# MoE token gather for experts 1 to 7 moved from one-hot matmuls to an indirect DMA of token rows kept in DRAM, with PE transposes after it

A Trainium2 kernel in raw Bass, reviewed for correctness before it was run.

## The reference

~~~python
import jax, jax.numpy as jnp
from jax import lax
import numpy as np
D_MODEL = 1024
BATCH = 1
SEQ = 256
DEPTH = 2
CHUNK = 64
QBLOCK = 128
HG_HEADS = 4
HG_DK = 128
HG_DV = 128
HG_WIDTH = HG_HEADS * HG_DK
SA_HEADS = 8
SA_DH = 64
SA_WIDTH = SA_HEADS * SA_DH
SA_LATENT = 128
IDX_HEADS = 4
IDX_DIM = 64
TOPK_MAX = 256
SB_HEADS = 8
SB_DH = 64
SB_WIDTH = SB_HEADS * SB_DH
N_BRANCH = 3
BRANCH_WIDTH = 512
D_FF = 2816
N_EXPERTS = 8
TOP_K_EXPERTS = 2
D_FF_EXPERT = 2816
N_DENSE = (DEPTH + 1) // 2
N_MOE = DEPTH // 2
PLE_DIM = 256
EPS = 1e-6
IN_SPLITS = (HG_WIDTH, HG_WIDTH, HG_HEADS * HG_DV, HG_HEADS * HG_DV,
             SA_WIDTH, SA_LATENT, IDX_HEADS * IDX_DIM, IDX_DIM, IDX_HEADS,
             SB_WIDTH, SB_WIDTH, SB_WIDTH, N_BRANCH * D_MODEL)
IN_WIDTH = sum(IN_SPLITS)
kernel_name = "hybrid_hgrn2_dsa_stickbreak_moe_block"
F32 = jnp.float32
def rmsnorm(x, g):
    xf = x.astype(F32)
    y = xf * lax.rsqrt(jnp.mean(xf * xf, axis=-1, keepdims=True) + EPS)
    return (y * g.astype(F32)).astype(x.dtype)
def hgrn2_mixer(q_in, f_in, i_in, g_in, lb, onorm):
    B, S, _ = q_in.shape
    nC = S // CHUNK
    lbf = lb.astype(F32)
    fpre = f_in.astype(F32)
    q = jax.nn.silu(q_in.astype(F32))
    log_f = jnp.log(lbf + (1.0 - lbf) * jax.nn.sigmoid(fpre))
    k = (1.0 - lbf) * jax.nn.sigmoid(-fpre)
    v = i_in.astype(F32)
    def to_chunks(t, d):
        return t.reshape(B, nC, CHUNK, HG_HEADS, d).transpose(1, 0, 3, 2, 4)
    causal = jnp.tril(jnp.ones((CHUNK, CHUNK), dtype=bool))[None, None, :, :, None]
    def step(state, inp):
        qc, kc, vc, lfc = inp
        b = jnp.cumsum(lfc, axis=2)
        diff = b[:, :, :, None, :] - b[:, :, None, :, :]
        decay = jnp.exp(jnp.where(causal, diff, -jnp.inf))
        scores = jnp.einsum('bhtd,bhsd,bhtsd->bhts', qc, kc, decay)
        o = jnp.einsum('bhts,bhsv->bhtv', scores, vc) + \
            jnp.einsum('bhtd,bhdv->bhtv', qc * jnp.exp(b), state)
        b_last = b[:, :, -1:, :]
        state = jnp.exp(b_last[:, :, 0, :])[..., None] * state + \
            jnp.einsum('bhsd,bhsv->bhdv', kc * jnp.exp(b_last - b), vc)
        return state, o
    state0 = jnp.zeros((B, HG_HEADS, HG_DK, HG_DV), F32)
    _, o = lax.scan(step, state0, (to_chunks(q, HG_DK), to_chunks(k, HG_DK),
                                   to_chunks(v, HG_DV), to_chunks(log_f, HG_DK)))
    o = o.transpose(1, 0, 3, 2, 4).reshape(B, S, HG_HEADS, HG_DV)
    o = rmsnorm(o, onorm).reshape(B, S, HG_HEADS * HG_DV)
    o = o * jax.nn.silu(g_in.astype(F32))
    return o.astype(q_in.dtype)
def dsa_mixer(q_in, c_in, iq_in, ik_in, iw_in, cnorm, wk, wv):
    B, S, _ = q_in.shape
    nb = S // QBLOCK
    topk = min(TOPK_MAX, S // 4)
    c = rmsnorm(c_in, cnorm)
    k = c @ wk
    v = c @ wv
    q = q_in.reshape(B, S, SA_HEADS, SA_DH)
    iq = iq_in.reshape(B, S, IDX_HEADS, IDX_DIM)
    ik = ik_in.astype(F32)
    iw = iw_in * (IDX_HEADS ** -0.5)
    kchunk = jnp.arange(S) // CHUNK
    gather = jax.vmap(lambda t, idx: t[idx])
    def blocks(t):
        return t.reshape((B, nb, QBLOCK) + t.shape[2:]).swapaxes(0, 1)
    def attend(blk):
        qb, iqb, iwb, qchunk = blk
        isc = jnp.einsum('bthd,bsd->bths', iqb.astype(F32), ik)
        isc = jnp.einsum('bths,bth->bts', jax.nn.relu(isc), iwb.astype(F32))
        adm = kchunk[None, :] <= qchunk[:, None]
        isc = jnp.where(adm[None], isc, -jnp.inf)
        _, sel = lax.top_k(isc, topk)
        valid = kchunk[sel] <= qchunk[None, :, None]
        k_sel = gather(k, sel).astype(F32)
        v_sel = gather(v, sel).astype(F32)
        logits = jnp.einsum('bthd,btkd->bthk', qb.astype(F32), k_sel) * (SA_DH ** -0.5)
        logits = jnp.where(valid[:, :, None, :], logits, -jnp.inf)
        w = jax.nn.softmax(logits, axis=-1)
        return jnp.einsum('bthk,btkd->bthd', w, v_sel)
    qchunks = (jnp.arange(S) // CHUNK).reshape(nb, QBLOCK)
    o = lax.map(attend, (blocks(q), blocks(iq), blocks(iw), qchunks))
    o = o.swapaxes(0, 1).reshape(B, S, SA_WIDTH)
    return o.astype(q_in.dtype)
def stick_breaking_mixer(q_in, k_in, v_in):
    B, S, _ = q_in.shape
    q = q_in.reshape(B, S, SB_HEADS, SB_DH).astype(F32)
    k = k_in.reshape(B, S, SB_HEADS, SB_DH).astype(F32)
    v = v_in.reshape(B, S, SB_HEADS, SB_DH).astype(F32)
    scale = SB_DH ** -0.5
    outs = []
    for j in range(S // QBLOCK):
        start = j * QBLOCK
        end = start + QBLOCK
        z = jnp.einsum('bthd,bshd->bhts', q[:, start:end], k[:, :end]) * scale
        t_pos = start + jnp.arange(QBLOCK)
        s_pos = jnp.arange(end)
        strict = s_pos[None, :] < t_pos[:, None]
        log_keep = jnp.where(strict, jax.nn.log_sigmoid(-z), 0.0)
        after = lax.cumsum(log_keep, axis=3, reverse=True) - log_keep
        A = jnp.where(strict, jnp.exp(jax.nn.log_sigmoid(z) + after), 0.0)
        outs.append(jnp.einsum('bhts,bshd->bthd', A, v[:, :end]))
    o = jnp.concatenate(outs, axis=1).reshape(B, S, SB_WIDTH)
    return o.astype(q_in.dtype)
def swiglu(v, wg, wu, wd):
    return (jax.nn.silu(v @ wg) * (v @ wu)) @ wd
def moe_swiglu(v, router, wg, wu, wd):
    logits = (v @ router).astype(F32)
    top_val, top_idx = lax.top_k(logits, TOP_K_EXPERTS)
    top_w = jax.nn.softmax(top_val, axis=-1)
    combine = jnp.sum(jax.nn.one_hot(top_idx, N_EXPERTS, dtype=F32) * top_w[..., None], axis=-2)
    combine = combine.astype(v.dtype)
    y = jnp.zeros_like(v)
    for e in range(N_EXPERTS):
        y = y + combine[..., e:e + 1] * swiglu(v, wg[e], wu[e], wd[e])
    return y
def setup_inputs(seed: int = 0) -> dict:
    key = jax.random.key(seed)
    ks = jax.random.split(key, 24)
    D = D_MODEL
    def nrm(k, shape, fan_in):
        return jax.random.normal(k, shape, F32) * (fan_in ** -0.5)
    def gain(k, shape):
        return 1.0 + 0.02 * jax.random.normal(k, shape, F32)
    return {
        "x": jax.random.normal(ks[0], (BATCH, SEQ, D), F32),
        "p": jax.random.normal(ks[1], (DEPTH, BATCH, SEQ, PLE_DIM), F32),
        "lb_param": 0.1 * jax.random.normal(ks[2], (DEPTH, HG_WIDTH), F32),
        "norm_mix": gain(ks[3], (DEPTH, D)),
        "w_in": nrm(ks[4], (DEPTH, D, IN_WIDTH), D),
        "hg_onorm": gain(ks[5], (DEPTH, HG_DV)),
        "sa_cnorm": gain(ks[6], (DEPTH, SA_LATENT)),
        "sa_wk": nrm(ks[7], (DEPTH, SA_LATENT, SA_DH), SA_LATENT),
        "sa_wv": nrm(ks[8], (DEPTH, SA_LATENT, SA_DH), SA_LATENT),
        "w_branch": nrm(ks[9], (DEPTH, N_BRANCH, BRANCH_WIDTH, D), BRANCH_WIDTH),
        "w_out": nrm(ks[10], (DEPTH, D, D), D),
        "norm_ffn": gain(ks[11], (DEPTH, D)),
        "dense_wg": nrm(ks[12], (N_DENSE, D, D_FF), D),
        "dense_wu": nrm(ks[13], (N_DENSE, D, D_FF), D),
        "dense_wd": nrm(ks[14], (N_DENSE, D_FF, D), D_FF),
        "moe_router": nrm(ks[15], (N_MOE, D, N_EXPERTS), D),
        "moe_wg": nrm(ks[16], (N_MOE, N_EXPERTS, D, D_FF_EXPERT), D),
        "moe_wu": nrm(ks[17], (N_MOE, N_EXPERTS, D, D_FF_EXPERT), D),
        "moe_wd": nrm(ks[18], (N_MOE, N_EXPERTS, D_FF_EXPERT, D), D_FF_EXPERT),
        "norm_ple": gain(ks[19], (DEPTH, D)),
        "ple_gate": nrm(ks[20], (DEPTH, D, D), D),
        "ple_proj": nrm(ks[21], (DEPTH, PLE_DIM, D), PLE_DIM),
        "norm_final": gain(ks[22], (D,)),
    }
def reference(x, p, lb_param, norm_mix, w_in, hg_onorm, sa_cnorm, sa_wk, sa_wv, w_branch,
              w_out, norm_ffn, dense_wg, dense_wu, dense_wd, moe_router, moe_wg, moe_wu,
              moe_wd, norm_ple, ple_gate, ple_proj, norm_final):
    B, S, D = x.shape
    lb_sm = jax.nn.softmax(lb_param.astype(F32), axis=0)
    lb_all = jnp.cumsum(lb_sm, axis=0) - lb_sm[0:1]
    split_points = np.cumsum(np.array(IN_SPLITS))[:-1]
    h = x
    for i in range(DEPTH):
        u = rmsnorm(h, norm_mix[i])
        z = u @ w_in[i]
        (hq, hf, hi, hg, sq, sc, iq, ik, iw, bq, bk, bv, gz) = jnp.split(z, split_points, axis=-1)
        a = hgrn2_mixer(hq, hf, hi, hg, lb_all[i], hg_onorm[i])
        b = dsa_mixer(sq, sc, iq, ik, iw, sa_cnorm[i], sa_wk[i], sa_wv[i])
        c = stick_breaking_mixer(bq, bk, bv)
        branches = jnp.stack([a, b, c], axis=2)
        proj = jnp.einsum('bsnw,nwd->bsnd', branches, w_branch[i])
        gates = jax.nn.sigmoid(gz.astype(F32)).reshape(B, S, N_BRANCH, D).astype(proj.dtype)
        merged = jnp.sum(gates * proj, axis=2)
        h = h + merged @ w_out[i]
        v = rmsnorm(h, norm_ffn[i])
        if i % 2 == 0:
            j = i // 2
            h = h + swiglu(v, dense_wg[j], dense_wu[j], dense_wd[j])
        else:
            j = i // 2
            h = h + moe_swiglu(v, moe_router[j], moe_wg[j], moe_wu[j], moe_wd[j])
        ple_g = jax.nn.sigmoid((rmsnorm(h, norm_ple[i]) @ ple_gate[i]).astype(F32)).astype(h.dtype)
        h = h + ple_g * (p[i] @ ple_proj[i])
    return rmsnorm(h, norm_final)
_drawn_inputs = setup_inputs
def setup_inputs(seed=0):
    import zlib
    import numpy as np
    out = dict(_drawn_inputs(seed))
    spreads = {}
    factors = {'lb_param': 5.36,
     'hg_onorm': 3.237,
     'sa_cnorm': 3.633,
     'norm_ple': 6.096,
     'norm_final': 2.832}
    for name, (base, spread) in spreads.items():
        noise = np.random.default_rng([zlib.crc32(name.encode()), seed]).standard_normal(out[name].shape)
        drawn = base * np.exp(spread * noise) if base else spread * noise
        out[name] = __import__('jax').numpy.asarray(drawn.astype(out[name].dtype))
    for name, factor in factors.items():
        out[name] = (out[name] * factor).astype(out[name].dtype)
    return out
~~~

## The kernel before

This version passed the check below.

Parts that the change does not touch are left out, as marked.

~~~python
import concourse.bass as bass
from concourse import mybir
from contextlib import ExitStack
P = 128
SEQ, D = 256, 1024
DEPTH = 2
NT = SEQ // P
KC = D // P
WIDTH = 512
HG_H, SA_H, SB_H, DH, IDX_H = 4, 8, 8, 64, 4
TOPK = 64
FF = 2816
FS = 256
NS = FF // FS
NE = 8
Q = 32
NB = (3, 2, 3, 2, 3, 2, 3, 2)
CAPS = [Q * n for n in NB]
RANK = (7, 3, 0, 4, 1, 5, 2, 6)
PLE = 256
EPS = 1e-6
SCALE = DH ** -0.5
GRAN = 4 * 512
RAW = 4
WR = 3
REPLACED = -3.0e38
MASKED = -1.0e30
COLS = dict(bq=3012, bk=3524, bv=4036, sq=2048, sx=2560, hq=0, hf=512, hi=1024, hg=1536, gz=4548)
SLICES = [(COLS[n], 452 if n == "sx" else 512) for n in ("bq", "bk", "sx", "bv", "sq", "hq", "hf", "hi", "hg")]
BRANCHES = (2, 1, 0)
SLICES += [(COLS["gz"] + n * D + half * 512, 512) for n in BRANCHES for half in range(2)]
NZ = len(SLICES)
IN_ORDER = [(0, 0), (1, 0), (0, 1), (1, 1)] + [(s, q) for s in range(2, NZ) for q in range(2)]
SLICE_DONE = {g: s for g, (s, q) in enumerate(IN_ORDER) if q == 1}
PLE_ORDER = ["proj"] + [(half, q) for half in range(2) for q in range(2)]
T_BANKS = dict(mix=(2, 6), merged=(4, 6), ffn=(4, 6), moe=(4, 6), ple=(0, 4))
DOWN = (0, 4)
PROJ, GATE = (2, 6), (0, 4)
G_BR = 2 * NZ
G_OUT = G_BR + 6
G_FF = G_OUT + 4
# ... lines 42 to 44 left out
WIDTHS = (1024, 1024, 768)
MOE_ORDER = [(kind, 0, q) for kind in ("gate", "up") for q in range(4)]
# ... lines 47 to 51 left out
PER_E = len(MOE_ORDER)
PAIRS = len(WIDTHS)
N_MOE = NE * PER_E
N_ALL = M0 + N_MOE + 5
ARENA_SLOTS = 7
RING_SLOTS = 2 * WR
EXTRA = ("keys", "states", "split_hi", "split_lo")
FIRST_EXTRA = ARENA_SLOTS + RING_SLOTS
def pair_of(ring):
    return [ARENA_SLOTS + ring, ARENA_SLOTS + WR + ring]
FREED = [FIRST_EXTRA + i for i in range(len(EXTRA))] + [5, 6, 4]
# ... lines 63 to 65 left out
EARLY = {M0 - 4: 0, M0 - 3: 1}
TAIL = 8
PLE_SLOTS = range(ARENA_SLOTS)
LOADS = list(range(N_MOE - TAIL)) + [N_MOE + i for i in range(3)] + list(range(N_MOE - TAIL, N_MOE)) + [N_MOE + 3, N_MOE + 4]
# ... lines 70 to 80 left out
RING_DONE = N_MOE - TAIL
OVER_SLOT = [slot for slot in range(ARENA_SLOTS) if held[slot][-1] < N_MOE][0]
def build(nc, x, p, lb_param, norm_mix, w_in, hg_onorm, sa_cnorm, sa_wk, sa_wv, w_branch, w_out,
          norm_ffn, dense_wg, dense_wu, dense_wd, moe_router, moe_wg, moe_wu, moe_wd, norm_ple,
          ple_gate, ple_proj, norm_final, out):
    f32, f32r, i32, u32, u8 = (mybir.dt.float32, mybir.dt.float32r, mybir.dt.int32, mybir.dt.uint32,
                               mybir.dt.uint8)
    ALU, ACT, AX = mybir.AluOpType, mybir.ActivationFunctionType, mybir.AxisListType
    ctx = ExitStack()
    with ctx:
        def sb(name, cols, dt=f32):
            return ctx.enter_context(nc.sbuf_tensor(name, [P, cols], dt))
        def sem(name):
            return ctx.enter_context(nc.semaphore(name))
        h = sb("h", NT * D)
        expert_ring = sb("expert_ring", 2 * WR * GRAN)
        ring_at = nc.sbuf_base - 4 * 2 * WR * GRAN
        whi = nc.alloc_sbuf_tensor_at("whi", [P, WR * GRAN], f32r, offset=ring_at)
        wlo = nc.alloc_sbuf_tensor_at("wlo", [P, WR * GRAN], f32r, offset=ring_at + 4 * WR * GRAN)
        ahi, alo = sb("ahi", 5120, f32r), sb("alo", 5120, f32r)
        ffT_area = nc.alloc_sbuf_tensor_at("ffT_area", [P, 2 * D], f32, offset=nc.sbuf_base - 4 * 2 * 5120)
        split_area = [nc.alloc_sbuf_tensor_at(name, [P, GRAN], f32, offset=nc.sbuf_base - 4 * first)
                      for name, first in (("split_area_hi", 2 * 5120 - 2048), ("split_area_lo", 5120 - 2048))]
        ff_area = nc.alloc_sbuf_tensor_at("ff_area", [P, 2 * 768], f32, offset=nc.sbuf_base - 4 * 5120)
        ARENA = RAW * GRAN + 18688
        arena = sb("arena", ARENA)
        ident, later, ones = sb("ident", P), sb("later", P), sb("ones", P)
        cnorm, wk2, wv2 = sb("cnorm", P), sb("wk2", P), sb("wv2", P)
        slots_iota = sb("slots_iota", P)
        masks = sb("masks", 8 * P, u8)
        router = sb("router", KC * NE)
        lbp = sb("lbp", 2 * HG_H)
        lb, oml = sb("lb", 2 * HG_H), sb("oml", 2 * HG_H)
        lbt = sb("lbt", 4 * HG_H)
        neg_half = sb("neg_half", 8)
        small = sb("small", 111)
        gains = sb("gains", 6 * KC + DEPTH)
        psel = ahi[:, 4608:4864]
        biggest, spare, order = sb("biggest", 1, i32), sb("spare", 1), sb("expert_order", NE, u32)
        ps = ctx.enter_context(nc.psum_tensor("ps", [P, 8 * 512], f32))
        def bank(b, n=512, off=0):
            return ps[:, b * 512 + off:b * 512 + off + n]
        def raw(slot):
            if slot >= FIRST_EXTRA:
                where = EXTRA[slot - FIRST_EXTRA]
                if where == "keys":
                    return arena[:, T + 1024:T + 1024 + GRAN]
                if where == "states":
                    return arena[:, T + 3072:T + 3072 + GRAN]
# ... lines 130 to 133 left out
        WORK = RAW * GRAN
        ZHG = WORK + 6144
        T = ZHG + 4096
# ... lines 137 to 147 left out
        squares_out = wk(T + 5120, NT * D)
        def u_nat(t):
            return wk(ZHG + 1024 + t * D, D)
        def onorm(layer):
# ... lines 152 to 183 left out
        sb_sig, sb_masked = sem("sb_sig"), sem("sb_masked")
        c_squares, c_rstd, c_ready = sem("c_squares"), sem("c_rstd"), sem("c_ready")
        sa_relu, sa_neg_max, sa_exp = sem("sa_relu"), sem("sa_neg_max"), sem("sa_exp")
        hg_sig, hg_gsig, hg_gs, hg_x = sem("hg_sig"), sem("hg_gsig"), sem("hg_gs"), sem("hg_x")
        hg_ss, hg_rstd = sem("hg_ss"), sem("hg_rstd")
        d_silu, d_ff, d_tr, d_thi, d_tlo = (sem("dense_silu"), sem("dense_ff"), sem("dense_ffT"),
                                            sem("dense_ffT_hi"), sem("dense_ffT_lo"))
        pt_ready, pt_hi, pt_lo = sem("pT_ready"), sem("pT_hi"), sem("pT_lo")
        vt_act, vt_dve = sem("vT_act"), sem("vT_dve")
        v_nat = sem("v_natural")
        router_done, gap, gap_exp = sem("router_done"), sem("gap"), sem("gap_exp")
        sel_ready, pos_done, pos_ready, total_done = (sem("sel_ready"), sem("pos_done"), sem("pos_ready"),
                                                      sem("total_done"))
        last_combined, out_scaled = sem("last_combined"), [sem("out_scaled0"), sem("out_scaled1")]
        gate_tile0 = sem("gate_tile0")
        onehot, turned_out = sem("onehot"), sem("turned_places_out")
        gathered, x_act, x_dve = sem("gathered"), sem("x_out_act"), sem("x_out_dve")
        m_silu, m_ff, m_tr, m_fft = sem("moe_silu"), sem("moe_ff"), sem("moe_ffT_psum"), sem("moe_ffT")
        m_y, m_y_moved, order_ready = sem("moe_y"), sem("moe_y_moved"), sem("order_ready")
        spread, turned, combined, added = (sem("spread_places"), sem("places_turned"), sem("expert_combined"),
                                           sem("expert_added"))
        stored = sem("stored")
# ... lines 206 to 236 left out
        ORDER = [("up", 0, 0), ("up", 0, 1)]
        for j in range(1, NS):
            ORDER += [("up", j, 0), ("up", j, 1), ("down", j - 1, 0)]
        ORDER += [("down", NS - 1, 0)]
        def moe_granule(e, k):
            def rows_of(a, rows, cols):
                if isinstance(e, int):
                    return a[0, e, rows, cols]
                return a[0, bass.ds(e, 1), rows, cols].rearrange("e k f -> (e k) f")
            kind, j, q = MOE_ORDER[k]
            if kind == "down":
                return [(rows_of(moe_wd, slice(j * FS + i * P, j * FS + i * P + P), slice(0, D)), "wide", i) for i in range(2)]
            a, w = moe_wg if kind == "gate" else moe_wu, WIDTHS[j]
            return [(rows_of(a, slice((2 * q + c) * P, (2 * q + c + 1) * P), slice(j * D, j * D + w)), "cut", (c, w))
                    for c in range(2)]
        def ff_granule(k, part, wg, wu, down):
            kind, j, q = ORDER[k]
            if kind == "down":
# ... lines 255 to 269 left out
        AT = {4: [0], 5: [1, 2], 6: [3], 7: [4, 5], 8: [6, 7], 9: [8, 9], 10: [10], 11: [11], 12: [12], 13: [13], 14: [14],
              15: [15], 17: [16], 18: [17], 19: [18], 20: [19, 20]}
        AT.update({g: [g] for g in range(21, 33)})
        N_STEPS = 33
        LEVEL0 = 22
        AT_DVE = dict(AT)
        AT_DVE.update({16: [16], 17: [], 18: [17], 19: []})
        ACT_STEPS = [0, 4, 5, 6, 7, 8, 9, 10, 11, 12, 16, 17, 18, 19, 20, 21, 31, 32]
        DVE_STEPS = [0, 2, 3, 4, 7, 9, 10, 11, 14, 15, 16, 17, 19, 20, 21] + list(range(22, 33))
        def upto(steps, layer, i):
            return layer * len(steps) + sum(s <= i for s in steps)
        A_BR, A_OUT = NZ, NZ + 6
        ACT_OUT = list(range(NZ))
        DVE_OUT = [0, 1, 2, 3, 4, 6, 7, 8] + list(range(A_BR, A_OUT))
# ... lines 284 to 288 left out
        ISC, RELU = (WORK + 5120, WORK + 5248), (WORK + 5504, WORK + 1024)
        HQ, HK, HF, HS, HACC, HCROSS, HSG, HGS = (T, T + 1024, T + 2048, T + 3072, T + 4096, T + 5120, T + 5632,
                                                  T + 6656)
        HX = (ZHG, ZHG + 1024)
        PNAT = T + 7936
        SA_PARTS = [(8, 128, 0, 0), (4, 256, 1024, 8), (4, 256, 2048, 12)]
        DSIL, DFF = T, T + 512
# ... lines 296 to 303 left out
        LOGITS, COMB, SEL, POS = T, T + 32, T + 64, T + 96
        TOP, GAP = T + 128, T + 160
        VO, FFTO = T + 3072, T + 4096
        SIL, FFN_, CPN, CSB, Y = T + 256, T + 512, T + 768, T + 1024, T + 1536
        SPREAD, YM, TURNED = T + 256, T + 6656, T + 7680
        VT = T + 5120
        XG = T + 5120
        PT = (4096, 4096)
# ... lines 312 to 330 left out
        LAST_BANKS = (0, 1, 4, 5)
        KEYS, TOP_KEYS, SORTED, IS, PRODUCT, POS_R, ONE_R, TWO_R, SEL_R, COMB_R, CAP_R, CAP_E, COUNT = (
            0, 8, 16, 32, 96, 160, 176, 192, 208, 224, 240, 256, 264)
        def blocks(ap, m):
            return ap.rearrange("p (b two m) -> p b two m", two=2, m=m)
        def width_of(n):
# ... lines 337 to 366 left out
        def _(sp):
# ... lines 368 to 422 left out
            with overflow(sp):
                with sp.Fori(0, 2) as lap, sp.Fori(0, NE) as ex:
                    e = lap * NE + ex
                    with sp.Fori(0, NS) as j:
                        def over_up(a, _, q):
                            return a[0, bass.ds(ex, 1), q * 512:(q + 1) * 512, bass.ds(j * FS, FS)]\
                                .rearrange("e k f -> (e k) f")
                        def over_down(_):
                            return moe_wd[0, bass.ds(ex, 1), bass.ds(j * FS, FS), :].rearrange("e k f -> (e k) f")
                        for q in range(3):
                            sp.wait_ge(o_used, e * (3 * NS + 1) + j * 3 + q + 1)
                            for src, how, w in ff_granule((0, 1, 3 * NS - 1)[q], over_up, moe_wg, moe_wu, over_down):
                                sp.dma_start(place(OVER_SLOT, how, w), src).then_inc(o_landed, 16)
            for t in range(NT):
                sp.wait_ge(out_scaled[t], t + 1)
                sp.dma_start(out[0, t * P:(t + 1) * P, :], u_nat(t)).then_inc(stored, 16)
            sp.wait_ge(stored, 16 * NT)
        @block.gpsimd
        def _(pool):
            count = [0]
            def link(ins):
                count[0] += 1
                ins.then_inc(pool_chain, 1)
                pool.wait_ge(pool_chain, count[0])
            link(pool.memset(ident[:, :], 0.0))
            link(pool.memset(later[:, :], 0.0))
            pool.memset(ones[:, :], 1.0).then_inc(pool_consts, 1)
            link(pool.memset(neg_half[:, :], -0.5))
            pool.affine_select(out=ident[:, :], in_=ident[:, :], compare_op=ALU.not_equal, fill=1.0,
                               base=0, pattern=[[-1, P]], channel_multiplier=1).then_inc(pool_consts, 1)
            pool.affine_select(out=later[:, :], in_=later[:, :], compare_op=ALU.is_ge, fill=1.0,
                               base=0, pattern=[[-1, P]], channel_multiplier=1).then_inc(pool_consts, 1)
            pool.iota(slots_iota[:, :], [[1, P]], base=0, channel_multiplier=0,
                      allow_small_or_imprecise_dtypes=True).then_inc(pool_consts, 1)
            def build_masks():
                pool.wait_ge(pool_consts, 4)
                mf = wk(T, 8 * P)
                link(pool.memset(mf, 0.0))
                link(pool.tensor_copy(mf[:, 0:P], ident[:, :]))
                for i in range(7):
                    m = 1 << i
                    v = blocks(mf[:, (i + 1) * P:(i + 2) * P], m)[:, :, 1, :]
                    link(pool.memset(v, 1.0))
                    link(pool.affine_select(out=v, in_=v, compare_op=ALU.is_ge, fill=0.0, base=0,
                                            pattern=[[-2 * m, P // (2 * m)], [0, m]], channel_multiplier=1))
                    link(pool.affine_select(out=v, in_=v, compare_op=ALU.is_ge, fill=0.0, base=m - 1,
                                            pattern=[[2 * m, P // (2 * m)], [0, m]], channel_multiplier=-1))
                pool.tensor_copy(masks[:, :], mf).then_inc(pool_consts, 1)
            def inverse_root(src, dst, n, over, ready, value, done):
                pool.wait_ge(ready, value)
                link(pool.tensor_scalar(src, src, 1.0 / over, EPS, ALU.mult, ALU.add))
                pool.tensor_tensor(dst, src, neg_half[:, 0:n], ALU.pow).then_inc(done, 1)
            def norm(r):
                inverse_root(ss, rstd(r), 2, D, squares, 2 * (r + 1), rstd_ready)
            def last_norm():
                before_last = 2 * 3 * DEPTH
                for t in range(NT):
                    pool.wait_ge(squares, before_last + t + 1)
                    link(pool.tensor_scalar(ss[:, t:t + 1], last_ss[:, t:t + 1], 1.0, D * EPS, ALU.mult, ALU.add))
                for t in range(NT):
                    pool.wait_ge(squares, before_last + NT + t + 1)
                    link(pool.tensor_tensor(ss[:, t:t + 1], ss[:, t:t + 1], last_ss[:, 2 + t:3 + t], ALU.add))
                    pool.tensor_tensor(rstd(3 * DEPTH, t), ss[:, t:t + 1], neg_half[:, 0:1], ALU.pow).then_inc(rstd_ready, 1)
            def sb_mask(layer, part):
                keep, beta = wk(K0 if part != 1 else K1, 1024), wk(BETA + 1024 * part, 1024)
                for k, (a, fill) in enumerate(((keep, 1.0), (beta, 0.0))):
                    pool.wait_ge(sb_sig, 2 * (3 * layer + part) + k + 1)
                    v, heads = (a.rearrange("p (h s) -> p h s", h=8), 8) if part == 0 else \
                        (a.rearrange("p (h s) -> p h s", h=4)[:, :, P:2 * P], 4)
                    pool.affine_select(out=v, in_=v, compare_op=ALU.is_gt, fill=fill, base=0,
                                       pattern=[[0, heads], [-1, P]], channel_multiplier=1).then_inc(sb_masked, 1)
            def mixer(layer, i):
                if i in (1, 2, 3):
# ... lines 496 to 499 left out
                    inverse_root(hss, hrstd, 8, P, hg_ss, layer + 1, hg_rstd)
            for layer in range(DEPTH):
                norm(3 * layer)
                if layer == 0:
                    build_masks()
                for g in range(G_FF):
                    for i in AT.get(g, []):
                        mixer(layer, i)
                norm(3 * layer + 1)
                norm(3 * layer + 2)
            last_norm()
        @block.scalar
        def _(act):
            def copy(dst, src):
                return nc.scalar.activation(dst, src, ACT.Copy)
            def split_hi(ring, src, w):
                for o, v in zip(halves(whi, ring, w), halves(src, 0, w)):
                    copy(o, v).then_inc(hi_ready, 1)
            def convert(n):
# ... lines 519 to 626 left out
            for layer in range(DEPTH):
# ... lines 628 to 730 left out
                else:
                    act.wait_ge(rstd_ready, 5)
                    act.wait_ge(hg_natural, 2)
                    for t in range(NT):
                        nc.scalar.activation(u_nat(t), u_nat(t), ACT.Copy, scale=rstd(4, t)).then_inc(v_nat, 1)
                    act.wait_ge(gap, 1)
                    for i, sign in enumerate((-1.0, 1.0)):
                        last = nc.scalar.activation(wk(GAP + 10 + 2 * i, 2), wk(GAP, 2), ACT.Sigmoid, scale=sign)
                    last.then_inc(gap_exp, 1)
                    load_gain_row(norm_final)
                    act.wait_ge(gathered, 1)
                    copy(x_half_of(0, 0), bank(6, 4 * CAPS[0])).then_inc(x_act, 1)
                    nc.scalar.activation(spare[:, :], ident[:, 0:1], ACT.Silu)
                    for e in range(NE):
                        q = e % 2
                        for k, (kind, j, part) in enumerate(MOE_ORDER):
                            n = M0 + e * PER_E + k
                            if kind == "gate" and part < rounds(e) and j > 0:
                                ffT_out(e, j - 1, part)
                            if kind == "gate" and part == 3:
                                act.wait_ge(gemm_done, n + 1)
                                nc.scalar.activation(sil[:, 0:row(e)], bank(0, row(e)), ACT.Silu).then_inc(m_silu, 1)
                            if kind == "down" and j in (7, 8)[0:rounds(e)]:
                                ffT_out(e, PAIRS - 1, j - 7)
                            if k == PER_E - 1:
                                if e > 0:
                                    act.wait_ge(combined, NT * e)
                                act.wait_ge(gemm_done, n + 1)
                                if NB[e] == 3:
                                    copy(wk(YM, 768)[0:96], bank(2, 768)[0:96]).then_inc(m_y, 1)
                                else:
                                    copy(wk(YM, 512), bank(2)).then_inc(m_y, 1)
                            if e == NE - 1 and PER_E - 7 <= k < PER_E - 4:
                                convert(M0 + N_MOE + k - (PER_E - 7))
                            if kind == "down" and j == 4:
                                act.wait_ge(turned, e + 1)
                                rows = slice(0, 96 if NB[e] == 3 else P)
                                copy(wk(TURNED, NT * P)[rows], bank(7, NT * P)[rows]).then_inc(turned_out, 1)
                            if kind == "down" and j == 6 and e == NE - 1:
                                hi_of_p()
                            if kind == "down" and j == 6 and e + 1 < NE:
                                act.wait_ge(gathered, 2 * e + 3)
                                copy(x_half_of(e + 1, 0), bank(7, 4 * CAPS[e + 1])).then_inc(x_act, 1)
                    with overflow(act):
                        with act.Fori(0, 2 * NE * NS) as u:
# ... lines 776 to 804 left out
            act.wait_ge(u_ready, 4)
            nc.scalar.activation(u_nat(1)[:, 512:D], u_nat(1)[:, 512:D], ACT.Copy, scale=rstd(3 * DEPTH, 1)).then_inc(out_scaled[1], 1)
        @block.vector
        def _(dve):
            V = nc.vector
# ... lines 810 to 1030 left out
            for layer in range(DEPTH):
# ... lines 1032 to 1133 left out
                else:
# ... lines 1135 to 1160 left out
                    def place_by_rank(e):
                        for t in range(NT):
                            V.tensor_scalar(psel[:, t * P:(t + 1) * P], slots_iota[:, :], by_rank(POS_R, e, t),
                                            by_rank(SEL_R, e, t), ALU.is_equal, ALU.mult).then_inc(onehot, 1)
                    def place_tokens(e, done, weighted=False):
                        for t in range(NT):
# ... lines 1167 to 1210 left out
                    def move_fourth(e, n):
                        dve.wait_ge(gemm_done, n + 1)
                        if e > 0:
                            dve.wait_ge(combined, NT * e)
                        for b in range(3):
                            last = V.tensor_copy(wk(YM + 768, 256)[tile_rows(b)], bank(2, 256, 256 * b)[tile_rows(3)])
                        last.then_inc(m_y_moved, 1)
                    def add_expert(e, t):
                        dve.wait_ge(combined, NT * e + t + 1)
                        add_to_h(h[:, t * D:(t + 1) * D], bank(2, 1024)).then_inc(added, 1)
                        dve.wait_ge(added, NT * e + t + 1)
                    def add_last_expert():
# ... lines 1223 to 1258 left out
                        V.memset(wk(GAP, 1), 0.0).then_inc(h_half, 2)
                    place_tokens(0, onehot)
                    dve.wait_ge(gathered, 2)
                    V.tensor_copy(x_half_of(0, 1), bank(7, 4 * CAPS[0])).then_inc(x_dve, 1)
                    dve.wait_ge(total_done, 1)
                    sort_experts()
                    for e in range(NE):
                        q = e % 2
                        for k, (kind, j, part) in enumerate(MOE_ORDER):
# ... lines 1268 to 1270 left out
                            if kind == "up" and part == 3:
                                dve.wait_ge(m_silu, e * PAIRS + j + 1)
                                dve.wait_ge(gemm_done, n + 1)
                                V.tensor_tensor(ff[:, 0:row(e)], sil[:, 0:row(e)], bank(4, row(e)), ALU.mult).then_inc(m_ff, 1)
                            if e == NE - 1 and PER_E - 7 <= k < PER_E - 4:
                                convert(M0 + N_MOE + k - (PER_E - 7))
                            if e == NE - 1 and k == PER_E - 1:
                                add_last_expert()
                            if kind == "down" and j == 1 and e + 1 < NE:
                                dve.wait_ge(gathered, 2 * (e + 1))
                                place_by_rank(e + 1)
                            if kind == "down" and j == 2 and e == 0:
                                dve.wait_ge(gap_exp, 1)
                                for i, o in enumerate((one, two)):
                                    w = by_tile(GAP + 10 + 2 * i, 1, 1).broadcast_to([P, NT, NE])
                                    last = V.tensor_tensor(o, o, w, ALU.mult)
                                link(last)
                                link(V.tensor_tensor(by_tile(COMB, 8, 16), one, two, ALU.add))
                                for i, o in enumerate((ranked(ONE_R), ranked(TWO_R))):
                                    w = by_tile(GAP + 10 + 2 * i, 1, 1).broadcast_to([P, NT, NE])
                                    last = V.tensor_tensor(o, o, w, ALU.mult)
                                link(last)
                                link(V.tensor_tensor(sorting(COMB_R, 2 * NE), sorting(ONE_R, 2 * NE), sorting(TWO_R, 2 * NE), ALU.add))
                            if kind == "down" and j == 3:
                                if e > 0:
                                    dve.wait_ge(turned, e)
                                spread_places(e)
                            if kind == "down" and j == 6 and e == NE - 1:
                                lo_of_p()
                            if kind == "down" and j == 7 and e + 1 < NE:
                                dve.wait_ge(gathered, 2 * e + 4)
                                V.tensor_copy(x_half_of(e + 1, 1), bank(7, 4 * CAPS[e + 1])).then_inc(x_dve, 1)
                            if k == PER_E - 1 and NB[e] == 3:
                                move_fourth(e, n)
                first = base + G_PLE0 if layer == 0 else M0 + N_MOE
                r = 3 * layer + 2
                lo_of_transposes("ple", 0, r)
# ... lines 1308 to 1325 left out
                else:
                    convert(first + 2 + WR)
                    dve.wait_ge(gain_row_landed, 32)
                    for half in range(2):
                        for t in range(NT):
                            gated(half, t).then_inc(h_last, 1)
                            dve.wait_ge(h_last, 2 * half + t + 1)
                            o = slice(half * 512, half * 512 + 512)
                            V.scalar_tensor_tensor(out=u_nat(t)[:, o], in0=h[:, t * D + half * 512:t * D + half * 512 + 512],
                                                   scalar=float(D ** 0.5), in1=gain_row[:, o], op0=ALU.mult, op1=ALU.mult)\
                                .then_inc(u_ready, 1)
                    dve.wait_ge(u_ready, 4)
            dve.wait_ge(rstd_ready, 3 * DEPTH + 1)
            V.tensor_scalar(u_nat(0), u_nat(0), rstd(3 * DEPTH, 0), None, ALU.mult).then_inc(out_scaled[0], 1)
            dve.wait_ge(rstd_ready, 3 * DEPTH + 2)
            V.tensor_scalar(u_nat(1)[:, 0:512], u_nat(1)[:, 0:512], rstd(3 * DEPTH, 1), None, ALU.mult).then_inc(out_scaled[1], 1)
        @block.tensor
        def _(pe):
            TE = nc.tensor
# ... lines 1345 to 1589 left out
            pe.wait_ge(first_gain, 16)
            TE.transpose(bank(4, 2 * KC), gain_rows[0:2 * KC, :], ident[0:2 * KC, 0:2 * KC]).then_inc(gains_turned, 1)
            pe.wait_ge(x_half[0], 32)
            transpose_h("mix", 0)
            keep_busy(8)
            pe.wait_ge(gains_landed, 48)
            pe.wait_ge(gains_ready, 1)
            TE.transpose(bank(4, rows, 64), gain_rows[0:rows, :], ident[0:rows, 0:rows]).then_inc(gains_turned, 1)
            for layer in range(DEPTH):
                base = layer * L1
# ... lines 1600 to 1648 left out
                if layer == 0:
# ... lines 1650 to 1653 left out
                    def turn_ff(i):
# ... lines 1655 to 1657 left out
                        for c in range(2):
                            for t in range(NT):
                                last = TE.transpose(bank(turned_bank(i), P, c * SEQ + t * P),
                                                    wk(DFF + t * FS + c * P, P), ident[:, :])
                        last.then_inc(d_tr, 1)
                    for k, (kind, j, q) in enumerate(ORDER):
# ... lines 1664 to 1684 left out
                else:
# ... lines 1686 to 1706 left out
                    TE.matmul(bank(4, NE), ones[:, :], s0, start=True, stop=False)
                    TE.matmul(bank(4, NE), ones[:, :], s1, start=False, stop=True).then_inc(total_done, 1)
                    keep_busy(3, 0)
                    def gather_rank(e, half, b=7):
                        for c in range(4):
                            for t in range(NT):
                                last = TE.matmul(bank(b, CAPS[e], c * CAPS[e]), u_nat(t)[:, (4 * half + c) * P:(4 * half + c + 1) * P],
                                                 psel[:, t * P:t * P + CAPS[e]].bitcast(f32), start=t == 0, stop=t == 1)
                        last.then_inc(gathered, 1)
                    def comb_transposed(done, begun):
                        for t in range(NT):
                            last = TE.transpose(bank(5, P, t * P), wk(CPN + t * P, P), ident[:, :])
                            if t == 0:
                                last.then_inc(begun, 1)
                        last.then_inc(done, 1)
                    def turn_places(e):
                        n = 96 if NB[e] == 3 else P
                        for t in range(NT):
                            last = TE.transpose(bank(7, P, t * P)[0:n], wk(SPREAD + t * P, n), ident[:, :])
                        last.then_inc(turned, 1)
                    def combine(e, t, banks):
                        for half in range(2):
                            rows = slice(0, 96) if NB[e] == 3 else slice(64 * half, 64 * half + 64)
                            y = wk(YM + 512 * half, 512) if NB[e] == 3 else wk(YM, 512)
                            last = TE.matmul(bank(banks[half]), wk(TURNED + t * P, P)[rows], y[rows], start=True, stop=True)
                        return last
# ... lines 1733 to 1748 left out
                    def up_granule(e, n, part, first, width):
                        pe.wait_ge(*landed_when(n))
                        for c in range(2):
                            x = tokens_x(e, 2 * part + c, CAPS[e])
                            last = narrow_products(e, first, lambda b: x[:, b * Q:b * Q + Q], raw_of(n)[:, c * D:c * D + width],
                                                   width, part == 0 and c == 0, part == 3 and c == 1)
# ... lines 1755 to 1773 left out
                    def transpose_ff(e, d, round):
# ... lines 1775 to 1779 left out
                        o = [bank(6, P, r * P) for r in range(4)]
                        tokens, fourth = ident[:, 0:96], ident[:, 96:P]
                        if NB[e] == 2:
                            for r in range(4 if d < PAIRS - 1 else 3):
                                last = TE.transpose(o[r], ff[:, r * P:(r + 1) * P], ident[:, :])
                        elif d < PAIRS - 1:
                            for r in range(3):
                                last = TE.transpose(o[r], ff[:, (3 * round + r) * P:(3 * round + r + 1) * P], ident[:, :])
                        elif round == 0:
                            for r in range(3):
# ... lines 1790 to 1797 left out
                        last.then_inc(m_tr, 1)
                    pe.wait_ge(v_nat, NT)
                    pe.wait_ge(onehot, 2)
                    for half in range(2):
                        gather_rank(0, half, 6 + half)
                    for e in range(NE):
                        q = e % 2
                        for k, (kind, j, part) in enumerate(MOE_ORDER):
                            n = M0 + e * PER_E + k
                            if kind != "down":
                                if kind == "gate" and j == 0 and part in (0, 2):
                                    pe.wait_ge((x_act, x_dve)[part // 2], e + 1)
# ... lines 1810 to 1814 left out
                                if e > 0 and k in (1, 4):
# ... lines 1816 to 1820 left out
                                    else:
                                        pe.wait_ge(added, NT * (e - 1) + 1)
                                    combine(e - 1, t, (2, 3)).then_inc(combined, 1)
                                if kind == "gate" and part < rounds(e) and j > 0:
                                    transpose_ff(e, j - 1, part)
                                continue
                            d = j // 4
                            pe.wait_ge(m_fft, round_no(e, d, 1 if j == 8 else rounds(e)))
                            if j == 0 and e > 0:
                                pe.wait_ge(added, NT * e)
                            down_granule(e, n, j)
                            if j in (6, 7)[0:rounds(e)]:
                                transpose_ff(e, PAIRS - 1, j - 6)
                            if j == 4:
                                pe.wait_ge(spread, e + 1)
                                turn_places(e)
                            if j == 6 and e == NE - 1:
                                pe.wait_ge(turned_out, NE)
                                turn_p()
                            if j in (6, 7) and e + 1 < NE:
                                if j == 6:
                                    pe.wait_ge(onehot, 2 * e + 4)
                                    pe.wait_ge(turned_out, e + 1)
                                else:
                                    pe.wait_ge(x_act, e + 2)
                                gather_rank(e + 1, j - 6)
                    pe.wait_ge(m_y, NE)
                    combine(NE - 1, 0, LAST_BANKS[0:2])
                    combine(NE - 1, 1, LAST_BANKS[2:4]).then_inc(last_combined, 1)
                    with overflow(pe):
                        with pe.Fori(0, 2) as lap, pe.Fori(0, NE) as ex:
                            e = lap * NE + ex
                            pe.wait_ge(o_onehot, e * 4 + 4)
                            comb_transposed(o_ct, o_used)
                            pe.wait_ge(v_nat, NT)
                            for half in range(2):
                                for c in range(4):
                                    for t in range(NT):
                                        last = TE.matmul(bank(6 + half, P, c * P), u_nat(t)[:, (4 * half + c) * P:(4 * half + c + 1) * P],
                                                         psel[:, t * P:(t + 1) * P].bitcast(f32), start=t == 0, stop=t == 1)
                                last.then_inc(o_gathered, 1)
                            with pe.Fori(0, NS) as j:
# ... lines 1863 to 1874 left out
                                for c in range(2):
                                    last = TE.transpose(bank(4, P, c * P), wk(FFN_ + c * P, P), ident[:, :])
                                    if c == 0:
                                        last.then_inc(o_used, 1)
# ... lines 1879 to 1928 left out
_INS = ["x", "p", "lb_param", "norm_mix", "w_in", "hg_onorm", "sa_cnorm", "sa_wk", "sa_wv", "w_branch", "w_out",
        "norm_ffn", "dense_wg", "dense_wu", "dense_wd", "moe_router", "moe_wg", "moe_wu", "moe_wd", "norm_ple",
        "ple_gate", "ple_proj", "norm_final"]
def kernel(**inputs):
# ... lines 1933 to 1938 left out
    for name in _INS:
        a = _np.ascontiguousarray(inputs[name])
        arrays[f"in_{name}"] = a
        args.append(nc.dram_tensor(f"in_{name}", a.shape, _mybir.dt.from_np(a.dtype), kind="ExternalInput").ap())
    args.append(nc.dram_tensor("out_h", (1, SEQ, D), _mybir.dt.float32, kind="ExternalOutput").ap())
# ... lines 1944 to 1947 left out
~~~

## The change

The normalised rows `u_nat` are stored once to a DRAM tensor `v_rows`. For every expert after the first, two one-column matmuls of the one-hot `psel` against `token_ids` give the token number of each slot. GpSimd then fetches those rows by indirect DMA into the `YM` area, and PE only transposes them into bank 7. This replaces sixteen fp32 gather matmuls per expert with two tiny ones and eight transposes, so that PE has more time for the expert weights.

~~~diff
--- before.py
+++ after.py
@@ -116,8 +116,11 @@
         small = sb("small", 111)
         gains = sb("gains", 6 * KC + DEPTH)
         psel = ahi[:, 4608:4864]
         biggest, spare, order = sb("biggest", 1, i32), sb("spare", 1), sb("expert_order", NE, u32)
+        token_of = sb("token_of_slot", NE, u32)
+        token_ids = sb("token_ids", NT)
+        v_dram = nc.dram_tensor("v_rows", (SEQ, D), f32).ap()
         ps = ctx.enter_context(nc.psum_tensor("ps", [P, 8 * 512], f32))
         def bank(b, n=512, off=0):
             return ps[:, b * 512 + off:b * 512 + off + n]
         def raw(slot):
@@ -189,9 +192,11 @@
         d_silu, d_ff, d_tr, d_thi, d_tlo = (sem("dense_silu"), sem("dense_ff"), sem("dense_ffT"),
                                             sem("dense_ffT_hi"), sem("dense_ffT_lo"))
         pt_ready, pt_hi, pt_lo = sem("pT_ready"), sem("pT_hi"), sem("pT_lo")
         vt_act, vt_dve = sem("vT_act"), sem("vT_dve")
-        v_nat = sem("v_natural")
+        v_nat, v_stored, slots_done, slots_ready = (sem("v_natural"), sem("v_stored"), sem("slots_done"),
+                                                    sem("slots_ready"))
+        tokens_landed, token_ids_ready = sem("tokens_landed"), sem("token_ids_ready")
         router_done, gap, gap_exp = sem("router_done"), sem("gap"), sem("gap_exp")
         sel_ready, pos_done, pos_ready, total_done = (sem("sel_ready"), sem("pos_done"), sem("pos_ready"),
                                                       sem("total_done"))
         last_combined, out_scaled = sem("last_combined"), [sem("out_scaled0"), sem("out_scaled1")]
@@ -453,8 +458,10 @@
             pool.affine_select(out=later[:, :], in_=later[:, :], compare_op=ALU.is_ge, fill=1.0,
                                base=0, pattern=[[-1, P]], channel_multiplier=1).then_inc(pool_consts, 1)
             pool.iota(slots_iota[:, :], [[1, P]], base=0, channel_multiplier=0,
                       allow_small_or_imprecise_dtypes=True).then_inc(pool_consts, 1)
+            pool.iota(token_ids[:, :], [[P, NT]], base=0, channel_multiplier=1,
+                      allow_small_or_imprecise_dtypes=True).then_inc(token_ids_ready, 1)
             def build_masks():
                 pool.wait_ge(pool_consts, 4)
                 mf = wk(T, 8 * P)
                 link(pool.memset(mf, 0.0))
@@ -473,8 +480,20 @@
                 link(pool.tensor_scalar(src, src, 1.0 / over, EPS, ALU.mult, ALU.add))
                 pool.tensor_tensor(dst, src, neg_half[:, 0:n], ALU.pow).then_inc(done, 1)
             def norm(r):
                 inverse_root(ss, rstd(r), 2, D, squares, 2 * (r + 1), rstd_ready)
+            def gather_rows():
+                for t in range(NT):
+                    pool.wait_ge(v_nat, t + 1)
+                    pool.dma_start(v_dram[t * P:(t + 1) * P, :], u_nat(t)).then_inc(v_stored, 16)
+                pool.wait_ge(v_stored, 16 * NT)
+                for e in range(1, NE):
+                    pool.wait_ge(slots_ready, e)
+                    if e > 1:
+                        pool.wait_ge(combined, NT * (e - 1))
+                    pool.indirect_dma_start(out=wk(YM, D)[0:CAPS[e]], out_offset=None, in_=v_dram[:, :],
+                                            in_offset=bass.IndirectOffsetOnAxis(ap=token_of[0:CAPS[e], e:e + 1], axis=0))\
+                        .then_inc(tokens_landed, 16)
             def last_norm():
                 before_last = 2 * 3 * DEPTH
                 for t in range(NT):
                     pool.wait_ge(squares, before_last + t + 1)
@@ -505,8 +524,10 @@
                 for g in range(G_FF):
                     for i in AT.get(g, []):
                         mixer(layer, i)
                 norm(3 * layer + 1)
+                if layer == 1:
+                    gather_rows()
                 norm(3 * layer + 2)
             last_norm()
         @block.scalar
         def _(act):
@@ -754,8 +775,10 @@
                                 ffT_out(e, PAIRS - 1, j - 7)
                             if k == PER_E - 1:
                                 if e > 0:
                                     act.wait_ge(combined, NT * e)
+                                if e + 1 < NE:
+                                    act.wait_ge(gathered, 2 * e + 4)
                                 act.wait_ge(gemm_done, n + 1)
                                 if NB[e] == 3:
                                     copy(wk(YM, 768)[0:96], bank(2, 768)[0:96]).then_inc(m_y, 1)
                                 else:
@@ -1276,9 +1299,12 @@
                                 convert(M0 + N_MOE + k - (PER_E - 7))
                             if e == NE - 1 and k == PER_E - 1:
                                 add_last_expert()
                             if kind == "down" and j == 1 and e + 1 < NE:
-                                dve.wait_ge(gathered, 2 * (e + 1))
+                                if e == 0:
+                                    dve.wait_ge(gathered, 2)
+                                else:
+                                    dve.wait_ge(slots_done, e)
                                 place_by_rank(e + 1)
                             if kind == "down" and j == 2 and e == 0:
                                 dve.wait_ge(gap_exp, 1)
                                 for i, o in enumerate((one, two)):
@@ -1294,8 +1320,11 @@
                             if kind == "down" and j == 3:
                                 if e > 0:
                                     dve.wait_ge(turned, e)
                                 spread_places(e)
+                            if kind == "down" and j == 3 and e + 1 < NE:
+                                dve.wait_ge(slots_done, e + 1)
+                                V.tensor_copy(token_of[:, e + 1:e + 2], bank(7, 1, 500)).then_inc(slots_ready, 1)
                             if kind == "down" and j == 6 and e == NE - 1:
                                 lo_of_p()
                             if kind == "down" and j == 7 and e + 1 < NE:
                                 dve.wait_ge(gathered, 2 * e + 4)
@@ -1712,8 +1741,19 @@
                             for t in range(NT):
                                 last = TE.matmul(bank(b, CAPS[e], c * CAPS[e]), u_nat(t)[:, (4 * half + c) * P:(4 * half + c + 1) * P],
                                                  psel[:, t * P:t * P + CAPS[e]].bitcast(f32), start=t == 0, stop=t == 1)
                         last.then_inc(gathered, 1)
+                    def tokens_of_slots():
+                        for t in range(NT):
+                            last = TE.matmul(bank(7, 1, 500), psel[:, t * P:(t + 1) * P].bitcast(f32), token_ids[:, t:t + 1],
+                                             start=t == 0, stop=t == NT - 1)
+                        last.then_inc(slots_done, 1)
+                    def turn_rows(e, half):
+                        n = CAPS[e]
+                        for c in range(4):
+                            last = TE.transpose(bank(7, n, c * n), wk(YM + (4 * half + c) * P, P)[0:n], ident[0:n, 0:n])
+                        last.then_inc(gathered, 1)
+                    pe.wait_ge(token_ids_ready, 1)
                     def comb_transposed(done, begun):
                         for t in range(NT):
                             last = TE.transpose(bank(5, P, t * P), wk(CPN + t * P, P), ident[:, :])
                             if t == 0:
@@ -1830,21 +1870,26 @@
                                 pe.wait_ge(added, NT * e)
                             down_granule(e, n, j)
                             if j in (6, 7)[0:rounds(e)]:
                                 transpose_ff(e, PAIRS - 1, j - 6)
+                            if j == 2 and e + 1 < NE:
+                                pe.wait_ge(onehot, 2 * e + 4)
+                                if e > 0:
+                                    pe.wait_ge(slots_ready, e)
+                                tokens_of_slots()
                             if j == 4:
                                 pe.wait_ge(spread, e + 1)
                                 turn_places(e)
                             if j == 6 and e == NE - 1:
                                 pe.wait_ge(turned_out, NE)
                                 turn_p()
                             if j in (6, 7) and e + 1 < NE:
                                 if j == 6:
-                                    pe.wait_ge(onehot, 2 * e + 4)
+                                    pe.wait_ge(tokens_landed, 16 * (e + 1))
                                     pe.wait_ge(turned_out, e + 1)
                                 else:
                                     pe.wait_ge(x_act, e + 2)
-                                gather_rank(e + 1, j - 6)
+                                turn_rows(e + 1, j - 6)
                     pe.wait_ge(m_y, NE)
                     combine(NE - 1, 0, LAST_BANKS[0:2])
                     combine(NE - 1, 1, LAST_BANKS[2:4]).then_inc(last_combined, 1)
                     with overflow(pe):
~~~

## The check

The check is the build for the chip, then a run in the instruction-level simulator with its race detector on. The run must end, and the outputs must be finite and agree with the reference within bounds. The ways it can end:

A. it passes
B. a data race: two accesses to the same memory (SBUF, PSUM or DRAM) that nothing orders, a PSUM bank conflict among them
C. a semaphore race: a wait that different increments can meet, or an increment or clear that is not ordered with a wait and can change what the wait sees
D. deadlock or hang: instructions wait on each other for ever, whether the build finds the cycle, the simulator stops, or the run times out
E. NaN or inf turns up in an output or on the way
F. wrong values: finite, but they differ from the reference by more than the check allows
G. a read of memory that was never written or still holds another tile's data, or an access out of bounds
H. the build refuses the kernel: no space, an operand or instruction that the hardware rules do not allow, or a check of the builder such as low-precision accumulation
I. the chip stops the program with an error

## The review, before the run

**Bank 7, the least trusted place.** Bank 7 gains a new use: `tokens_of_slots` writes column 500 at down j == 2, and DVE reads it at j == 3 with `V.tensor_copy(token_of[:, e + 1:e + 2], bank(7, 1, 500))`. The neighbours in the bank need checking one by one.

- Before the write: the last reader of bank 7 is the DVE copy into `x_half_of(e, 1)`. PE has waited for `x_dve` at e + 1 in the gate granules. The ACT copy is covered by `x_act`. Safe.
- The next `tokens_of_slots` waits for `slots_ready`. Safe.
- `turn_rows` at j == 6 waits for `tokens_landed`, which follows `slots_ready` through GpSimd. Safe.
- `turn_places(e)` at j == 4 waits only for `pe.wait_ge(spread, e + 1)`. On DVE, `spread_places(e)` comes first, then `dve.wait_ge(slots_done, e + 1)` and the copy out of bank 7. The `spread` increment therefore says nothing about that copy.

PE's other visible waits between j == 2 and j == 4 are `m_fft`, which ACT appears to raise, and weight landings. Neither follows the DVE copy. So PE transposes into bank 7, columns 0 to 255, with nothing ordering them after the DVE read of column 500, in quadrants that both touch. The ACT read `copy(wk(TURNED, NT * P)[rows], bank(7, NT * P)[rows])` is unordered with it as well.

The bytes differ. The Trainium skill's PSUM page makes bank × quadrant the unit to guard, with disjoint columns and even two reads colliding. In time DVE probably finishes first, since two down granules of PE work separate the two. The outcome turns on whether the detector judges order by bank.

The old code orders such cases. `pe.wait_ge(gains_ready, 1)` stands before a transpose to bank 4 at column 64, away from the first 16 columns. ACT and DVE split their shared read of bank 2 by quadrant.

**YM reuse.**
- The DMA for expert e waits for `combined` at NT*(e-1), so `combine(e-2)` has read the old y.
- ACT's y write waits for `gathered` at 2e+4. DVE's `move_fourth` follows the same wait at j == 7.
- `YM` spans T+6656 to T+7680 and ends exactly at `TURNED`.
- The older `VT` use is finished long before, by way of PE and `slots_done`.

**Counts.**
- `gathered` is 2 after expert 0's gather, then 2e+3 and 2e+4 inside trip e, which matches the ACT and DVE waits.
- `slots_done` is e+1 after trip e. `place_by_rank(e + 1)` waits for e, so the previous `psel` has been read. Trip 0 waits for `gathered` 2.
- `slots_ready` reaches e when column e is written.
- `tokens_landed` at 16*(e+1) is exactly the DMAs for experts 1 to e+1, one in flight at a time.
- `v_stored` is waited for only at its full 32.

**Deadlock.** DVE j == 1, PE j == 2, DVE j == 3, GpSimd and PE j == 6 form a forward chain. GpSimd stays in `gather_rows` until expert 7's rows are issued. Its next work, `norm(5)`, needs squares that come after the experts. No cycle.

**Values.** Token ids are at most 255 and are multiplied by 0 or 1, so both matmul and conversion are exact. An empty slot now gathers row 0 instead of zeros. Its y is finite and, if `spread_places` builds zero places for empty slots as the combine requires, it adds nothing. Chunk (4*half+c) lands at column c*n as in the old gather; 4*96 = 384 stays below 500.

**Uninitialised reads and bounds.** `v_rows` is wholly written before the first gather. The transposes read only rows 0 to CAPS[e]-1, all 1024 columns of which the DMA wrote. Indices stay within 256 rows.

**Build.** The visible allocations come to 211,564 bytes per partition, and 40 more remain below 208 KiB. The indirect DMA is issued from GpSimd, as it must be. Transposes with 64 or 96 rows follow a pattern already in use.

Chances: A 0.29, B 0.60, C 0.02, D 0.02, E 0.01, F 0.02, G 0.01, H 0.03, I 0.00.

Forecast: B.

## The result

The version failed with a data race.

~~~text
PsumBankConflict: PSUM bank conflict (core 0): PE WRITE(ps) and the earlier DVE READ(ps) both use PSUM bank 7, partitions 0-31, and nothing orders them: the earlier instruction is DVE instruction #724 and engine PE is only synchronized with DVE instructions through #723. Two engines may not access one 2048-byte PSUM bank within the same 32-partition quadrant at the same time, reads included and whether or not their bytes overlap (here partitions 0-127 on DVE and 0-95 on PE): the bank is one single-ported RAM per partition and the hardware does not arbitrate. On trn2 the NEFF runs to completion and NRT reports TRAINIUM_NC_ERROR_TYPE_PSUM_COLLISION (NRT_EXEC_COMPLETED_WITH_ERR, code 1004), a colliding read can return corrupted data and a colliding Activation or DVE write is mostly dropped; measured for every pairing of a PE write, an Activation read or write and a DVE read or write in one block, clean across quadrants and across banks. Order the two with a semaphore wait, or put them on different banks. (neuron-cc's scheduler fences such pairs, in a pass concourse does not run; Tile serializes the accesses to each PSUM bank.)
Prior Instruction I-5407 : DVE TensorCopy wait:S[slots_done]>=1 out=[dt.uint32@token_of_slot_set+1:[[8, 128], [1, 1]]] in=[dt.float32@ps_set+4084:[[4096, 128], [1, 1]]]  update:S[slots_ready]++1
Current Instruction I-10751 :  PE Matmult wait:S[spread_places]>=1 out=[dt.float32@ps_set+3584:[[4096, 96], [1, 128]]] in=[dt.float32@ident_set:[[128, 128], [1, 128]], dt.float32@arena_set+18688:[[26880, 128], [1, 96]]] start_tensor_calc=True stop_tensor_calc=True is_transpose=True tile_size=(128, 128) tile_position=(0, 0) 
~~~

## The repair

A later version passed the same check. Against the failing version:

~~~diff
--- before.py
+++ after.py
@@ -1312,24 +1312,24 @@
                                     last = V.tensor_tensor(o, o, w, ALU.mult)
                                 link(last)
                                 link(V.tensor_tensor(by_tile(COMB, 8, 16), one, two, ALU.add))
                                 for i, o in enumerate((ranked(ONE_R), ranked(TWO_R))):
                                     w = by_tile(GAP + 10 + 2 * i, 1, 1).broadcast_to([P, NT, NE])
                                     last = V.tensor_tensor(o, o, w, ALU.mult)
                                 link(last)
                                 link(V.tensor_tensor(sorting(COMB_R, 2 * NE), sorting(ONE_R, 2 * NE), sorting(TWO_R, 2 * NE), ALU.add))
                             if kind == "down" and j == 3:
+                                if e + 1 < NE:
+                                    dve.wait_ge(slots_done, e + 1)
+                                    V.tensor_copy(token_of[:, e + 1:e + 2], bank(7, 1, 500)).then_inc(slots_ready, 1)
                                 if e > 0:
                                     dve.wait_ge(turned, e)
                                 spread_places(e)
-                            if kind == "down" and j == 3 and e + 1 < NE:
-                                dve.wait_ge(slots_done, e + 1)
-                                V.tensor_copy(token_of[:, e + 1:e + 2], bank(7, 1, 500)).then_inc(slots_ready, 1)
                             if kind == "down" and j == 6 and e == NE - 1:
                                 lo_of_p()
                             if kind == "down" and j == 7 and e + 1 < NE:
                                 dve.wait_ge(gathered, 2 * e + 4)
                                 V.tensor_copy(x_half_of(e + 1, 1), bank(7, 4 * CAPS[e + 1])).then_inc(x_dve, 1)
                             if k == PER_E - 1 and NB[e] == 3:
                                 move_fourth(e, n)
                 first = base + G_PLE0 if layer == 0 else M0 + N_MOE
                 r = 3 * layer + 2
~~~

## Which parts matter

Each of these was run through the same check:

- only the part of the repair at lines 1321 to 1321 (from `if e > 0:`) of the failing version: failed with a data race ("RaceCondition: Single-core race (core 0) / WRITE(token_of_slot) without proper synchronization with prior op WRITE(token_of_slot) which is DVE instruction #722, but this WRITE is only synchronized with DVE instructions through #720. / Prior Instruction I-5405 : DVE TensorCopy wait:S[slots_done]>=1 out=[dt.uint32@token_of_slot_set+1:[[8, 128], [1, 1]]] in=[dt.float32@ps_set+4084:[[4096, 128], [1, 1]]]  update:S[slots_ready]++1")
- only the part of the repair at lines 1324 to 1326 (from `if kind == "down" and j == 3 and e + 1 < NE:`) of the failing version: deadlocked ("DeadlockException: Deadlock detected! / simulate(): machine quiescent with 13 timeline(s) still parked — deadlock: /   core 0 I-10880: parked on SemWait { wait: SyncWait { sync_type: semaphore, id: 188, ant_name: Some("tokens_landed"), wait_mode: sem_ge_imm, wait_value: Some(16), wait_reg: None }, receive_overhead_ns: 12 }")

## Why

**The fault.** At down j == 3, DVE runs these lines in this order:

- `spread_places(e)`, whose work raises `spread`;
- `dve.wait_ge(slots_done, e + 1)`;
- `V.tensor_copy(token_of[:, e + 1:e + 2], bank(7, 1, 500)).then_inc(slots_ready, 1)`.

At down j == 4, PE runs `pe.wait_ge(spread, e + 1)` and then `turn_places(e)`, which writes bank 7 from column 0. The `spread` increment lies before the copy in DVE's program. PE's wait therefore covers DVE only up to the instruction before the copy.

**How the message comes about.** The numbers place it in trip e = 0.

- The earlier instruction writes `token_of_slot_set+1`, which is column e + 1 = 1, after `slots_done` >= 1. It reads `ps_set+4084`, which is 7*512 + 500.
- The later one waits for `spread_places` >= 1, which is e + 1 with e = 0. It writes `ps_set+3584`, the start of bank 7, on 96 partitions, as `NB[0]` = 3 requires. Its input at 18688 is T + 256 = `SPREAD`.
- The copy is DVE #724, and PE is synchronized through #723. That #723 is the instruction carrying the `spread` increment is inferred, since the body of `spread_places` is left out.

Column 500 and the transposes' columns share no bytes. They share bank 7 and its quadrants, which is what the detector judges.

**The repair.** The wait for `slots_done` and the copy move ahead of `spread_places(e)`. Then `spread` >= e + 1 implies that the copy has finished, and the existing PE wait covers it. ACT's read of bank 7 waits for `turned`, which follows that PE wait, so it too now comes after the copy. This is a real order, not a silenced check. It adds no cycle: PE issues `tokens_of_slots()` at j == 2, before it waits for `spread` at j == 4. For e = 7 no copy is made, before or after.

**The two parts.** They are the two halves of one move, and neither passes alone.

- With only the insertion, the old copy stays. Trip 0 writes column 1 of `token_of` twice, and the second write is not ordered with the first (DVE #722, synchronized only through #720). `slots_ready` would also rise twice in each of trips 0 to 6. The run stopped on the double write, so it does not show whether the bank conflict would also have been reported.
- With only the deletion, no copy exists and nothing raises `slots_ready`. In code order, GpSimd's `pool.wait_ge(slots_ready, e)` with e = 1 stands before the first indirect DMA, which alone raises `tokens_landed`. PE's `pe.wait_ge(tokens_landed, 16 * (e + 1))` at j == 6 of trip 0 needs 16, the value in the message. PE waits for the DMA, GpSimd waits for `slots_ready`, and the increment is missing. This is a starved wait, not a cycle.

An alternative is `pe.wait_ge(slots_ready, e + 1)` before `turn_places(e)` where e + 1 < NE (not run).

**Not settled.** The failing run stopped at the first conflict, so the ACT read against the copy, and trips after the first, were never reported. The whole repaired version passed, so the rest of the new gather path is sound under this check.

## On a chip

Yes, when the two accesses meet in time: the Trainium skill's PSUM page says that a TensorE write and a VectorE read in one bank and quadrant are not arbitrated, that the run ends with status 1004, and that a colliding read can return wrong data, disjoint columns included. By the code, a corrupted read here would be a token number that the indirect DMA then uses as a row index. Nothing shown measures whether they meet on a chip, but when DVE is the late engine, its `spread` increment frees PE just as the copy comes next.

## The review in hindsight

The review was right, and the deciding step was setting the order inside DVE's j == 3 block against the one semaphore that PE waits for: "The `spread` increment therefore says nothing about that copy." It then went by bank and quadrant, not by bytes, which is the rule the tool states.

One step is weak: "In time DVE probably finishes first, since two down granules of PE work separate the two." That takes PE to be the late engine. If PE has already reached `pe.wait_ge(spread, e + 1)`, the `spread` increment releases it while the copy is DVE's next instruction, so the two can overlap in that case. The two granules protect nothing there. The review itself hangs the outcome on whether the detector judges order by bank, so how much this timing added to the 0.29 on passing cannot be told.

The review also left open whether the detector judges by bank, although the page it cited describes the hazard as a hardware one at bank × quadrant. Its counts, its `YM` order and its finding of no deadlock agree with the repaired version passing.

## What to carry to other kernels

When a small result is put into a spare column of a PSUM bank already in use, list every access of another engine to that bank and find what orders each pair, by bank and 32-partition quadrant and not by columns. Of its own engine's instructions, a semaphore covers none issued after the increment, so a read placed after that increment is outside it. Moving the read in front of an increment that the next user already waits for can give the order without a new semaphore. Move it whole: here a copy left in both places raced with itself, and a copy left in neither starved a wait.
